# A change to a kernel

A Trainium2 kernel in Tile. Each change is traced through the code before it is run; then its result is given, and at the end why.

## The inputs

From the reference program:

~~~python
D_MODEL = 1024
BATCH = 1
SEQ = 1024
DEPTH = 2
GRID_W = 64
CTX_LEN = 256
A_WIDTH = D_MODEL // 4
A_GROUPS = 4
A_GDIM = A_WIDTH // A_GROUPS
CHUNK = 128
B_HEAD_DIM = 64
B_HEADS = (D_MODEL // 2) // B_HEAD_DIM
B_KV_HEADS = B_HEADS // 4
B_WIDTH = B_HEADS * B_HEAD_DIM
WINDOW = 128
BLOCK = 128
C_V_DIM = 64
C_QK_DIM = C_V_DIM // 2
C_HEADS = (D_MODEL // 4) // C_V_DIM
C_WIDTH = C_HEADS * C_V_DIM
Q_BLOCK = 128
MIX_WIDTH = A_WIDTH + B_WIDTH + C_WIDTH
PROJ_SIZES = (2 * A_WIDTH, B_WIDTH, B_KV_HEADS * B_HEAD_DIM, B_KV_HEADS * B_HEAD_DIM,
              C_HEADS * 2 * C_QK_DIM, C_HEADS * 2 * C_QK_DIM, C_WIDTH)
PROJ_WIDTH = sum(PROJ_SIZES)
D_FF = 256 * ((8 * D_MODEL // 3 + 255) // 256)
CONV_W = 3
ROPE_BASE = 10000.0
EPS = 1e-6
kernel_name = 'hybrid_parallel_heads_diffusion_trunk'
_drawn_inputs = setup_inputs
def setup_inputs(seed: int = 0) -> dict:
    key = jax.random.key(seed)
    ks = jax.random.split(key, 24)
    nrm = jax.random.normal
    f32 = jnp.float32
    L = DEPTH
    D = D_MODEL
    return {
        'x': nrm(ks[0], (BATCH, SEQ, D), f32),
        'c': nrm(ks[1], (BATCH, D), f32),
        'ctx': nrm(ks[2], (BATCH, CTX_LEN, D), f32),
        'c_ctx': nrm(ks[3], (D,), f32),
        'w_ada': nrm(ks[4], (L, D, 6 * D), f32) * (0.25 * D ** -0.5),
        'b_ada': nrm(ks[5], (L, 6 * D), f32) * 0.01,
        'norm1_g': 1.0 + 0.02 * nrm(ks[6], (L, D), f32),
        'norm2_g': 1.0 + 0.02 * nrm(ks[7], (L, D), f32),
        'w_in': nrm(ks[8], (L, D, PROJ_WIDTH), f32) * D ** -0.5,
        'a_ws': nrm(ks[9], (L, A_GROUPS, CHUNK, CHUNK), f32) * CHUNK ** -0.5,
        'a_bs': 1.0 + 0.02 * nrm(ks[10], (L, A_GROUPS, CHUNK), f32),
        'b_qnorm': 1.0 + 0.02 * nrm(ks[11], (L, B_HEAD_DIM), f32),
        'b_knorm': 1.0 + 0.02 * nrm(ks[12], (L, B_HEAD_DIM), f32),
        'b_sink': 0.5 * nrm(ks[13], (L, B_HEADS), f32),
        'c_qnorm': 1.0 + 0.02 * nrm(ks[14], (L, C_QK_DIM), f32),
        'c_knorm': 1.0 + 0.02 * nrm(ks[15], (L, C_QK_DIM), f32),
        'c_lam': 0.1 * nrm(ks[16], (L, 4, C_QK_DIM), f32),
        'c_subln': 1.0 + 0.02 * nrm(ks[17], (L, C_V_DIM), f32),
        'w_out': nrm(ks[18], (L, MIX_WIDTH, D), f32) * MIX_WIDTH ** -0.5,
        'w_up': nrm(ks[19], (L, D, 2 * D_FF), f32) * D ** -0.5,
        'conv_w': nrm(ks[20], (L, CONV_W, 1, 2 * D_FF), f32) * CONV_W ** -0.5,
        'conv_b': 0.01 * nrm(ks[21], (L, 2 * D_FF), f32),
        'w_down': nrm(ks[22], (L, D_FF, D), f32) * D_FF ** -0.5,
    }
def setup_inputs(seed=0):
    import zlib
    import numpy as np
    out = dict(_drawn_inputs(seed))
    spreads = {}
    factors = {'ctx': 3.442,
     'c_ctx': 2.785,
     'b_ada': 4.085,
     'norm1_g': 8.0,
     'norm2_g': 8.0,
     'a_bs': 8.0,
     'b_qnorm': 8.0,
     'b_knorm': 8.0,
     'b_sink': 8.0,
     'c_qnorm': 8.0,
     'c_knorm': 8.0,
     'c_lam': 8.0,
     'c_subln': 64.0,
     'conv_b': 8.0}
    for name, (base, spread) in spreads.items():
        noise = np.random.default_rng([zlib.crc32(name.encode()), seed]).standard_normal(out[name].shape)
        drawn = base * np.exp(spread * noise) if base else spread * noise
        out[name] = __import__('jax').numpy.asarray(drawn.astype(out[name].dtype))
    for name, factor in factors.items():
        out[name] = (out[name] * factor).astype(out[name].dtype)
    return out
~~~

## The kernel

This version passes the check below. Parts that the changes do not touch are left out, as marked.

~~~python
import math
from contextlib import ExitStack
import numpy as np
import concourse.bass as bass
import concourse.tile as tile
from concourse import mybir
from concourse._compat import with_exitstack
F32 = mybir.dt.float32
F32R = mybir.dt.float32r
BF16 = mybir.dt.bfloat16
AF = mybir.ActivationFunctionType
ALU = mybir.AluOpType
AX = mybir.AxisListType
PSUM = bass.MemoryType.PSUM
DRAM = bass.MemoryType.DRAM
HK = (16, 13, 20, 12)
WD = ("dddd", "dddd", "dddd", "dddd")
NE = ("d", "d", "d", "d", "d")
AD = "mmmmd"
AN = "am"
NF = (4, 4, 4, 4, 3, 3)
NH = (14, 20)
P = 128
D = 1024
KT = D // P
SEQ = 1024
LC = 256
NT = SEQ + LC
NLT = SEQ // P
DEPTH = 2
DFF = 2816
NFF = DFF // P
EPS = 1e-6
NEG = -1.0e30
CK, BK, CQ, BQ = 0, 256, 384, 640
NQK = 1152
KEYS = {"ck": (CK, 256, 32), "bk": (BK, 128, 64), "cq": (CQ, 256, 32), "bq": (BQ, 512, 64)}
TERMS = ((0, 0), (0, 1), (1, 0))
@with_exitstack
def trunk(ctx: ExitStack, tc: tile.TileContext, a: dict):
    nc = tc.nc
    act, dve, pool, pe, sp = nc.scalar, nc.vector, nc.gpsimd, nc.tensor, nc.sync
    def mkpool(name, bufs, side="left", space=None):
        kw = {"space": space} if space is not None else {}
        return tc.alloc_tile_pool(name=name, bufs=bufs, side=side, reuse_waits="tile", **kw)
    const = ctx.enter_context(tc.tile_pool(name="const", bufs=1))
    dram = ctx.enter_context(tc.tile_pool(name="dram", bufs=1, space=DRAM))
    wr = ctx.enter_context(tc.tile_pool(name="wr", bufs=3))
    ws = ctx.enter_context(tc.tile_pool(name="ws", bufs=3))
    sm = ctx.enter_context(tc.tile_pool(name="sm", bufs=4))
    cst = const.tile([P, 2 * P + 8], F32, name="cst")
# ... lines 52 to 55 left out
    cbf = const.tile([P, 3 * P], BF16, name="cbf")
    ident_bf, mask_l, mask_u = cbf[:, 0:P], cbf[:, P:2 * P], cbf[:, 2 * P:3 * P]
    NR = 42
    cols = const.tile([P, NR], F32, name="cols")
    bcol = const.tile([P, DEPTH, 48], F32, name="bcol")
    mods = const.tile([P, DEPTH, 48, 2], F32, name="mods")
    amod = const.tile([P, DEPTH, 2, KT, 2], F32, name="amod")
    cw = const.tile([P, DEPTH, 4, 2 * NFF], F32, name="cw")
    bsh = const.tile([P, DEPTH, 4], F32, name="bsh")
    sg = const.tile([P, DEPTH], F32, name="sg")
    nsink = const.tile([P, DEPTH, 8], F32, name="nsink")
    nlam = const.tile([P, DEPTH], F32, name="nlam")
    cpad = const.tile([P, KT, 32], F32, name="cpad")
    four = const.tile([P, 32], F32, name="four")
    st = {"wd": 0}
    wb = {"zs": 4, "sq": 3, "kn": 3, "st": 2}
    xh = const.tile([P, KT], F32, name="xh")
    hal = const.tile([P, 2, KT, 2], F32R, name="hal")
    x_s = dram.tile([P, KT, NT], F32, name="x_s")
    qk_s = {(L, cb): dram.tile([2, n, NT], F32, name=f"qk_s{cb}{L}") for L in range(DEPTH)
            for cb, n in ((3, 256), (2, 384), (1, 512))}
    vb_s = [dram.tile([P, NT // P, P], F32, name=f"vb_s{L}") for L in range(DEPTH)]
    vc_s = [dram.tile([P, 4, NT // P, 64], F32, name=f"vc_s{L}") for L in range(DEPTH)]
    o_s = [dram.tile([2, D, NT], F32, name=f"o_s{L}") for L in range(DEPTH)]
    tab_s = {(L, k): dram.tile([NT, 2, KEYS[k][2]], F32, name=f"tab_{k}{L}") for L in range(DEPTH) for k in KEYS}
    E_ = {'p': pool, 'd': dve}
    def bcast_row(ap1, n):
        return ap1.rearrange("(o n) -> o n", o=1).to_broadcast([P, n])
    def sub(eng, lo, src, hi):
        eng.tensor_tensor(out=lo, in0=src, in1=hi.bitcast(F32), op=ALU.subtract)
    def wunit(src, nk, ncol, ws=ws, eng=dve):
        raw = wr.tile([P, nk, ncol], F32, tag="raw", name="raw")
        sp.dma_start(out=raw, in_=src.rearrange("(k p) c -> p k c", p=P))
        hl = ws.tile([P, 2, nk, ncol], F32R, tag="ws", name="wsp")
        act.activation(out=hl[:, 0], in_=raw, func=AF.Copy)
        if eng is pool and nk * ncol > 256:
            for k in range(nk):
                sub(eng, hl[:, 1, k], raw[:, k], hl[:, 0, k])
        else:
            sub(eng, hl[:, 1], raw, hl[:, 0])
        return hl
    def mm3(ps, w, h, nk, stat_w=True, first=True, last=True):
        for k in range(nk):
            for q, (i, j) in enumerate(TERMS):
                s = first and k == 0 and q == 0
                e = last and k == nk - 1 and q == 2
                if stat_w:
                    pe.matmul(ps, w(i, k), h(j, k), start=s, stop=e)
                else:
                    pe.matmul(ps, h(i, k), w(j, k), start=s, stop=e)
    def mod_chunk(L, ch, mkps, mkpt, ev, mkraw):
        ps = mkps()
        for q in range(4):
            raw = mkraw()
            sp.dma_start(out=raw, in_=a["w_ada"][L, q * 256:q * 256 + 256, ch * 512:ch * 512 + 512]
                         .rearrange("(k p) c -> p k c", p=P))
            for i in range(2):
# ... lines 113 to 116 left out
        for c in range(4):
            pe.transpose(pt[:, c * P:c * P + P], ev[:, c * P:c * P + P], ident)
        md = mods[:, L, ch * 4:ch * 4 + 4, :]
        dve.tensor_reduce(out=md, in_=pt.rearrange("p (c j s) -> p c s j", j=4, s=32)[:, :, 0:2, :], axis=AX.X,
                          op=ALU.add)
        dve.tensor_tensor(out=md, in0=md, in1=bcol[:, L, ch * 4:ch * 4 + 4].unsqueeze(2).to_broadcast([P, 4, 2]),
                          op=ALU.add)
    def mod_wide(L, ch, ns, mkraw, mkacc, mktr):
        acc = [mkacc() for _ in range(ns)]
        for j in range(4):
            raw = mkraw()
            sp.dma_start(out=raw, in_=a["w_ada"][L, j * 256:j * 256 + 256, ch * 512:ch * 512 + 512]
                         .rearrange("(k p) c -> p k c", p=P))
            for k in range(2):
                for s in range(ns):
                    c1 = cpad[:, 2 * j + k, s:s + 1]
                    if j == 0 and k == 0:
                        act.activation(out=acc[s], in_=raw[:, k], func=AF.Identity, scale=c1)
                    else:
                        pr = mktr()
                        act.activation(out=pr, in_=raw[:, k], func=AF.Identity, scale=c1)
                        pool.tensor_tensor(out=acc[s], in0=acc[s], in1=pr, op=ALU.add)
        for s in range(ns):
            tr = mktr()
            dve.transpose(tr, acc[s])
            dve.tensor_reduce(out=st["modr"][:, :, ch, :, s].rearrange("p b m -> p m b"),
                              in_=tr.rearrange("p (m b j) -> p m b j", b=4, j=32), axis=AX.X, op=ALU.add)
    def mod_sum(L, c0, c1, ns, mkps):
        ps = mkps()
        n = (c1 - c0) * 4 * ns
        for b in range(4):
            pe.matmul(ps[32 * b:32 * b + 32, 0:n], four, st["modr"][:, b, c0:c1, :, 0:ns].rearrange("p c m s -> p (c m) s"),
                      start=True, stop=True)
        dve.tensor_tensor(out=mods[:, L, 4 * c0:4 * c1, 0:ns], in0=ps[:, 0:n].rearrange("p (c s) -> p c s", s=ns),
                          in1=bcol[:, L, 4 * c0:4 * c1].unsqueeze(2).to_broadcast([P, 4 * (c1 - c0), ns]), op=ALU.add)
    def mod_scale(L, which):
        g = cols[:, 16 * L + 8 * which:16 * L + 8 * which + 8]
        c0 = 8 + 24 * which
        for s in range(2 - L * which):
            dve.scalar_tensor_tensor(out=amod[:, L, which, :, s], in0=mods[:, L, c0:c0 + 8, s], scalar=1.0,
                                     in1=g, op0=ALU.add, op1=ALU.mult)
    def norm_front(src, mkps, mkbig, f=None, ss=None):
        ms = sm.tile([P, 2], F32, tag="nms", name="nms")
        if ss is None:
            sq = mkbig()
            act.activation(out=sq, in_=src, func=AF.Square)
            red = sm.tile([P, P], F32, tag="red", name="red", bufs=1)
            for w_ in (4, 2):
                dve.tensor_tensor(out=sq[:, 0:w_], in0=sq[:, 0:w_], in1=sq[:, w_:2 * w_], op=ALU.add)
            dve.tensor_tensor(out=red, in0=sq[:, 0], in1=sq[:, 1], op=ALU.add)
            ps = mkps()
            pe.transpose(ps[:, 0:P], red, ident)
            ss = ms[:, 0:1]
            dve.tensor_reduce(out=ss, in_=ps[:, 0:P], axis=AX.X, op=ALU.add)
        dve.tensor_scalar(out=ms[:, 1:2], in0=ss, scalar1=1.0 / D, scalar2=EPS, op0=ALU.mult, op1=ALU.add)
        rs = sm.tile([P, 1], F32, tag="nrs", name="nrs")
        pool.tensor_tensor(out=rs, in0=ms[:, 1:2], in1=mhalf[:, 0:1], op=ALU.pow)
        dg = sm.tile([P, P], F32, tag="dg", name="dg", bufs=2)
        dve.tensor_scalar(out=dg, in0=ident, scalar1=rs, scalar2=None, op0=ALU.mult)
        bc = mkps()
        pe.matmul(bc[:, 0:P], ones, dg, start=True, stop=True)
        f = mkbig() if f is None else f
        dve.tensor_tensor(out=f, in0=src, in1=bc[:, 0:P].unsqueeze(1).to_broadcast([P, KT, P]), op=ALU.mult)
        return f
    def norm_back(L, which, f, s, hi, lo, eng=pool, add='a'):
        for k in range(KT):
            sc, sh = amod[:, L, which, k, s:s + 1], mods[:, L, 24 * which + k, s:s + 1]
            if add == 'd' or (add == 'm' and k % 2):
                dve.tensor_scalar(out=f[:, k], in0=f[:, k], scalar1=sc, scalar2=sh, op0=ALU.mult, op1=ALU.add)
            else:
                act.activation(out=f[:, k], in_=f[:, k], func=AF.Identity, scale=sc, bias=sh)
        act.activation(out=hi, in_=f, func=AF.Copy)
        sub(eng, lo, f, hi)
    def norm_tile(L, which, src, s, hi, lo, mkps, mkbig, f=None, ss=None, eng=pool, add='a'):
        norm_back(L, which, norm_front(src, mkps, mkbig, f, ss), s, hi, lo, eng, add)
    def setup_c(ini, ips):
        cc = ini.tile([16, P], F32, name="cc")
        sp.dma_start(out=cc[0:8], in_=a["c"][0].rearrange("(k p) -> k p", p=P))
        sp.dma_start(out=cc[8:16], in_=a["c_ctx"].rearrange("(k p) -> k p", p=P))
        pr = ips()
        pe.transpose(pr[:, :16], cc, ident[:16, :16])
        th = ini.tile([P, 2, 16], F32, name="th")
        dve.tensor_copy(th[:, 0], pr[:, :16])
        act.activation(out=th[:, 1], in_=th[:, 0], func=AF.Tanh, scale=0.5)
        dve.scalar_tensor_tensor(out=th[:, 1], in0=th[:, 1], scalar=1.0, in1=th[:, 0], op0=ALU.add, op1=ALU.mult)
        dve.memset(cpad, 0.0)
        dve.tensor_reduce(out=four, in_=ident.rearrange("p (a i) -> p i a", i=32), axis=AX.X, op=ALU.add)
        for s in range(2):
            dve.tensor_scalar(out=cpad[:, :, s], in0=th[:, 1, 8 * s:8 * s + 8], scalar1=0.5, scalar2=None,
                              op0=ALU.mult)
        brow = ini.tile([96, P], F32, name="brow")
        sp.dma_start(out=brow, in_=a["b_ada"].rearrange("l (m p) -> (l m) p", p=P))
        pb = ips()
        pe.transpose(pb[:, :96], brow, ident[:96, :96])
        dve.tensor_copy(bcol, pb[:, :96].rearrange("p (l m) -> p l m", l=2))
    def setup(ini, ips):
        rows = ini.tile([NR, P], F32, name="rows")
        for L in range(DEPTH):
            sp.dma_start(out=rows[16 * L:16 * L + 8], in_=a["norm1_g"][L].rearrange("(k p) -> k p", p=P))
            sp.dma_start(out=rows[16 * L + 8:16 * L + 16], in_=a["norm2_g"][L].rearrange("(k p) -> k p", p=P))
            sp.dma_start(out=rows[32 + 4 * L:36 + 4 * L], in_=a["a_bs"][L])
            for h in range(2):
                sp.dma_start(out=rows[40 + L:41 + L, 64 * h:64 * h + 64], in_=a["c_subln"][L:L + 1, :])
        pr = ips()
        pe.transpose(pr[:, :NR], rows, ident[:NR, :NR])
        dve.tensor_copy(cols, pr[:, :NR])
    def load_wst(L, p, tag, mkp):
        wsr = p.tile([P, 512], F32, tag=tag, name="wsr", bufs=wb["zs"])
        sp.dma_start(out=wsr.rearrange("p (g q) -> p g q", g=4), in_=a["a_ws"][L].rearrange("g p q -> p g q"))
        pw = mkp()
        for g in range(4):
            pe.transpose(pw[:, g * P:g * P + P], wsr[:, g * P:g * P + P], ident)
        wst = st["wst"] = p.tile([P, 4, P], F32, tag="wst", name="wst", bufs=1)
        dve.tensor_copy(wst, pw.rearrange("p (g q) -> p g q", g=4))
    def setup2(ini, L, mkp):
        if L == 0:
            mk = ini.tile([P, 3 * P], F32, name="mk")
            sp.dma_start(out=mk, in_=a["k_mask"])
            dve.tensor_copy(cbf, mk)
            dve.tensor_scalar(out=bsh, in0=cols[:, 32:40].rearrange("p (l g) -> p l g", l=2), scalar1=0.5,
                              scalar2=None, op0=ALU.mult)
        for nm, d in (("c", 32), ("b", 64)):
            base = ini.tile([P, 2, NT // P, d], F32, tag=f"base{nm}", name="tbase")
            sp.dma_start(out=base, in_=a[f"k_rope_{nm}"].rearrange("(i p) c d -> p c i d", p=P))
            for w in "kq":
                gt = ini.tile([P, 2, d], F32, tag="gt", name="gt", bufs=2)
                sp.dma_start(out=gt[:, 0], in_=bcast_row(a[f"{nm}_{w}norm"][L], d))
                if w == "q":
                    dve.tensor_scalar(out=gt[:, 0], in0=gt[:, 0], scalar1=float(d) ** -0.5, scalar2=None,
                                      op0=ALU.mult)
                gg = gt.rearrange("p c (a b f) -> p c a b f", a=2, b=2)
                for b in range(2):
                    dve.tensor_copy(gg[:, 1, :, b, :], gg[:, 0, :, 1 - b, :])
                tb = ini.tile([P, 2, NT // P, d], F32, tag="tb", name="tb")
                for c in range(2):
                    E_["dp"[L]].tensor_tensor(out=tb[:, c], in0=base[:, c],
                                       in1=gt[:, c].unsqueeze(1).to_broadcast([P, NT // P, d]), op=ALU.mult)
                for c in range(2):
                    sp.dma_start(out=tab_s[L, nm + w][:, c].rearrange("(i p) d -> p i d", p=P), in_=tb[:, c])
        li = 0.8 - 0.6 * math.exp(-0.3 * L)
        dve.tensor_scalar(out=sg[:, L:L + 1], in0=cols[:, 40 + L:41 + L], scalar1=1.0 - li, scalar2=None,
                          op0=ALU.mult)
        snk = ini.tile([P, 8], F32, tag="snk", name="snk")
        sp.dma_start(out=snk, in_=bcast_row(a["b_sink"][L], 8))
        dve.tensor_scalar(out=nsink[:, L, :], in0=snk, scalar1=-1.0, scalar2=None, op0=ALU.mult)
        lp = ini.tile([P, 4, 32], F32, tag="lp", name="lp")
        sp.dma_start(out=lp, in_=bcast_row(a["c_lam"][L].rearrange("m d -> (m d)"), 128)
                     .rearrange("p (m d) -> p m d", m=4))
        pd = ini.tile([P, 2, 32], F32, tag="pd", name="pd")
        dve.tensor_tensor(out=pd, in0=lp[:, 0:4:2, :], in1=lp[:, 1:4:2, :], op=ALU.mult)
        sd = ini.tile([P, 2], F32, tag="sd", name="sd")
        dve.tensor_reduce(out=sd, in_=pd, axis=AX.X, op=ALU.add)
        act.activation(out=sd, in_=sd, func=AF.Exp)
        dve.scalar_tensor_tensor(out=nlam[:, L:L + 1], in0=sd[:, 1:2], scalar=-li, in1=sd[:, 0:1],
                                 op0=ALU.add, op1=ALU.subtract)
    def setup3(ini, L, mkp):
        cr = ini.tile([2 * NFF, 4, P], F32, tag="cr", name="cr")
        for j in range(3):
            sp.dma_start(out=cr[:, j, :], in_=a["conv_w"][L, j, 0].rearrange("(f p) -> f p", p=P))
        sp.dma_start(out=cr[:, 3, :], in_=a["conv_b"][L].rearrange("(f p) -> f p", p=P))
        pc = mkp()
        for j in range(4):
            pe.transpose(pc[:, j * 44:j * 44 + 44], cr[:, j, :], ident[:44, :44])
        dve.tensor_copy(cw[:, L], pc[:, :176].rearrange("p (j f) -> p j f", j=4))
        dve.tensor_scalar(out=cw[:, L, :, NFF:], in0=cw[:, L, :, NFF:], scalar1=0.5, scalar2=None, op0=ALU.mult)
    def load_x(i, wk, mkps):
        src = a["x"][0, i * P:i * P + P, :] if i < NLT else a["ctx"][0, (i - NLT) * P:(i - NLT) * P + P, :]
        xin = wk.tile([P, D], F32, tag="xin", name="xin")
        sp.dma_start(out=xin, in_=src)
        xc = wk.tile([P, KT, P], F32, tag="xc", name="xc", bufs=3)
        sq = wk.tile([P, D], F32, tag="nb", name="nb")
        ss = sm.tile([P, 1], F32, tag="xss", name="xss")
        act.activation(out=sq, in_=xin, func=AF.Square, accum_out=ss)
        for g in range(2):
            px = mkps()
            for k in range(4):
                kk = 4 * g + k
                pe.transpose(px[:, k * P:k * P + P], xin[:, kk * P:kk * P + P], ident)
            if g:
                dve.tensor_copy(xc[:, 4:8], px.rearrange("p (k t) -> p k t", k=4))
            else:
                act.activation(out=xc[:, 0:4], in_=px.rearrange("p (k t) -> p k t", k=4), func=AF.Copy)
        sp.dma_start(out=x_s[:, :, i * P:i * P + P], in_=xc)
        return xc, ss
    def reload_x(i, wk):
        xc = wk.tile([P, KT, P], F32, tag="xc", name="xc", bufs=1)
        sp.dma_start(out=xc, in_=x_s[:, :, i * P:i * P + P])
        return xc
    def rms_rope(L, zap, key, ti, wk, kn):
        _, n, d = KEYS[key]
        ns = n // d
        tb = wk.tile([P, 2, 64], F32, tag="tab", name="tab", bufs=2)
        sp.dma_start(out=tb[:, :, :d], in_=tab_s[L, key][ti * P:ti * P + P])
        sq = wk.tile([P, 512], F32, tag="sq", name="sq", bufs=wb["sq"])
        act.activation(out=sq[:, :n], in_=zap, func=AF.Square)
        ss = sm.tile([P, 2, 8], F32, tag="ss", name="ss")
# ... lines 313 to 315 left out
        rs = sm.tile([P, 8], F32, tag="rs", name="rs")
# ... lines 317 to 319 left out
        r2 = wk.tile([P, 512], F32, tag="sq", name="r2", bufs=wb["sq"])
# ... lines 321 to 330 left out
    def to_scratch(src, nct, wk, mkps, store):
        tp = mkps()
        for c in range(nct):
            pe.transpose(tp[:, c * P:c * P + P], src[:, c * P:c * P + P], ident)
        st = wk.tile([P, 2 * 512], F32R, tag="st", name="st", bufs=wb["st"])
        n = nct * P
        act.activation(out=st[:, 0:n], in_=tp[:, :n], func=AF.Copy)
        sub(dve, st[:, n:2 * n], tp[:, :n], st[:, 0:n])
        store(st[:, 0:2 * n].bitcast(F32).rearrange("p (h c t) -> p h c t", h=2, t=P))
    def to_qk(src, nct, L, cb, ti, wk, mkps):
        dst = qk_s[L, cb][:, 0:nct * P, ti * P:ti * P + P]
        def store(st):
            if nct * P == qk_s[L, cb].shape[1]:
                sp.dma_start(out=dst.rearrange("h (c p) t -> p (h c) t", p=P), in_=st.rearrange("p h c t -> p (h c) t"))
            else:
                sp.dma_start(out=dst.rearrange("h p t -> p h t"), in_=st[:, :, 0])
        to_scratch(src, nct, wk, mkps, store)
    def inproj_w(L, cb, wx):
        return [wunit(a["w_in"][L, u * 256:u * 256 + 256, cb * 512:cb * 512 + 512], 2, 512, wx if u == 3 else ws,
                      eng=E_[WD[st["wd"]][u]]) for u in range(4)]
    def inproj(L, cb, tiles, hts, wk, wx, mkz, mkps, ws_=None):
        last = L == DEPTH - 1
        ws_ = ws_ or inproj_w(L, cb, wx)
        for i in tiles:
            kvonly = last and i >= NLT
            if kvonly and cb < 2:
                continue
            n = 256 if (kvonly and cb == 2) else 512
            zs = wk.tile([P, 512], F32, tag="zs", name="zs", bufs=wb["zs"])
            z = mkz()
            mm3(z[:, :n], lambda j, k: ws_[k // 2][:, j, k % 2, 0:n], lambda j, k: hts[i][:, j, k, :], KT, stat_w=False)
            act.activation(out=zs[:, :n], in_=z[:, :n], func=AF.Copy)
            z = zs
            if cb == 3:
                sp.dma_start(out=vc_s[L][:, :, i, :], in_=z[:, 256:512].rearrange("p (n d) -> p n d", d=64))
                ko = wk.tile([P, 512], F32, tag="kn", name="ko", bufs=wb["kn"])
                rms_rope(L, z[:, 0:256], "ck", i, wk, ko[:, 0:256])
                to_qk(ko, 2, L, 3, i, wk, mkps)
            elif cb == 2:
                sp.dma_start(out=vb_s[L][:, i, :], in_=z[:, 128:256])
                ko = wk.tile([P, 512], F32, tag="kn", name="ko", bufs=wb["kn"])
# ... lines 372 to 377 left out
            elif cb == 1:
                ko = wk.tile([P, 512], F32, tag="kn", name="kn", bufs=wb["kn"])
                rms_rope(L, z, "bq", i, wk, ko)
                to_qk(ko, 4, L, 1, i, wk, mkps)
            else:
                x2 = wk.tile([P, 512], F32, tag="sq", name="x2", bufs=wb["sq"])
# ... lines 384 to 389 left out
                sv_ = wk.tile([P, 512], F32, tag="kn", name="sv_", bufs=wb["kn"])
                act.activation(out=sv_[:, :256], in_=g[:, 256:512], func=AF.Square)
                ss = sm.tile([P, 2, 8], F32, tag="ss", name="ss")
# ... lines 393 to 396 left out
                rs = sm.tile([P, 8], F32, tag="rs", name="rs")
# ... lines 398 to 410 left out
                def store(st):
                    for h in range(2):
                        sp.dma_start(out=o_s[L][h, 0:256, i * P:i * P + P].rearrange("(c p) t -> p c t", p=P),
                                     in_=st[:, h])
                to_scratch(g, 2, wk, mkps, store)
        return ws_
    EW, KB = 642, 3
    def negmax(neg, s_ap, init, acc):
        dve.tensor_scalar(out=neg, in0=s_ap, scalar1=-1.0, scalar2=init, op0=ALU.mult, op1=ALU.min, accum_out=acc)
    def attend(units):
        units[0][0]()
        for i, (_, scores) in enumerate(units):
            if i + 1 < len(units):
                units[i + 1][0]()
            scores()
    def units_b(L, tiles, at, mkS, mkT, mkO):
# ... lines 427 to 436 left out
        def unit(g):
            u = {}
            def load():
                if g == 0:
                    V = both["V"] = at.tile([P, 6, P], F32, tag="V", name="Vb", bufs=1)
# ... lines 442 to 444 left out
                K = u["K"] = [at.tile([P, NT], F32R, tag="K", name="Kb", bufs=KB) for _ in range(2)]
# ... lines 446 to 451 left out
                qp = at.tile([P, 4, 2 * P], F32R, tag="q", name="qb", bufs=1)
# ... lines 453 to 458 left out
            def scores():
                K, q = u["K"], u["q"]
                u["dg"] = dgs = [at.tile([P, 4, P], F32, tag="dgb", name="dgb", bufs=2) for _ in tiles]
                lss = [sm.tile([P, 4], F32, tag="ls", name="ls") for _ in tiles]
                for hp in range(2):
                    pp = []
                    for ti, n in enumerate(tiles):
# ... lines 466 to 469 left out
                        pb = at.tile([P, 2, EW], F32, tag="e", name="pb", bufs=4)
# ... lines 471 to 473 left out
                        for j in range(2):
                            hd = 4 * g + 2 * hp + j
                            dve.tensor_copy(pb[:, j, nk:nk + 1], nsink[:, L, hd:hd + 1])
                            nms.append(sm.tile([P, 2], F32, tag="nm", name="nm"))
                        for j in range(2 if nw else 0):
                            hd = 4 * g + 2 * hp + j
                            lhs = q[ti][:, 2 * hp + j, :]
                            S = mkS()
# ... lines 482 to 489 left out
                        S = mkS()
# ... lines 491 to 509 left out
            def outputs(hp, pp):
                V = both["V"]
# ... lines 512 to 515 left out
                for kk in range(max(len(x_[1]) for x_ in info) + 1):
                    tis = [ti for ti in range(nq) if kk < len(info[ti][1])]
                    new = None
                    if tis:
# ... lines 520 to 524 left out
                        PT = at.tile([P, 512], F32, tag="PT", name="PT", bufs=3)
# ... lines 526 to 544 left out
                ob = at.tile([P, 512], F32, tag="PT", name="ob", bufs=3)
                act.activation(out=ob[:np_], in_=po[:np_], func=AF.Copy)
                dve.tensor_tensor(out=ob[:np_], in0=bc[:np_], in1=ob[:np_], op=ALU.mult)
                st = [at.tile([P, 512], F32R, tag="PT", name="stb", bufs=3) for _ in range(2)]
# ... lines 549 to 557 left out
    def units_c(L, hd, groups, at, mkS, mkT, mkO):
# ... lines 559 to 563 left out
        def unit(gi, tiles):
            nq = len(tiles)
            u = {}
            def load():
                if gi == 0:
                    K = head["K"] = [at.tile([P, NT], F32R, tag="K", name="Kc", bufs=KB) for _ in range(2)]
# ... lines 570 to 574 left out
                    V = head["V"] = at.tile([P, NT // P, 64], F32, tag="V", name="Vc", bufs=1)
                    sp.dma_start(out=V[:, :nkt], in_=vc_s[L][:, hd, k0 // P:])
                q = u["q"] = at.tile([P, 2, 2 * P], F32R, tag="qc", name="qc", bufs=2)
# ... lines 578 to 584 left out
            def scores():
                K, q = head["K"], u["q"]
                l1 = u["l1"] = sm.tile([P, 2, 2], F32, tag="l1", name="l1")
                Ps = []
                for ti in range(nq):
                    es = []
                    for m in range(2):
                        nm = sm.tile([P, 3], F32, tag="nmc", name="nmc")
                        e = at.tile([P, 2 * EW], F32, tag="e", name="ec", bufs=4)
                        acc = 3.0e38
                        for c, o in enumerate(range(0, nk, 512)):
                            w_ = min(512, nk - o)
                            S = mkS()
# ... lines 598 to 603 left out
                    rho = sm.tile([P, 2], F32, tag="rho", name="rho")
# ... lines 605 to 611 left out
            def outputs(Ps):
                V = head["V"]
# ... lines 614 to 616 left out
                def pv():
                    q0 = ready.pop(0)
                    nb = min(4, nkt - q0)
                    for b in range(nb):
                        for ti in range(nq):
                            pe.matmul(po[64 * ti:64 * ti + 64, 0:P], V[:, q0 + b, :],
                                      PTs[q0, ti][:, b * P:b * P + P],
                                      start=(q0 + b == 0), stop=(q0 + b == nkt - 1))
                    return nb * 233.0
                for q0, ti in todo:
# ... lines 627 to 630 left out
                    PT = PTs[q0, ti] = at.tile([P, 512], F32, tag="PT", name="PT", bufs=3)
# ... lines 632 to 639 left out
                on = at.tile([P, P], F32, tag="on", name="on")
                act.activation(out=on[:nr], in_=po[:nr, 0:P], func=AF.Copy)
                tail(on)
            def tail(on):
# ... lines 644 to 647 left out
                oq = at.tile([P, P], F32, tag="on", name="oq")
                act.activation(out=oq[:, :nr], in_=tq[:, :nr], func=AF.Copy)
                tq = oq
                o2 = at.tile([P, P], F32, tag="on", name="o2")
                act.activation(out=o2[:, :nr], in_=tq[:, :nr], func=AF.Square)
                ss = sm.tile([P, 2], F32, tag="css", name="css")
                dve.tensor_reduce(out=ss[:, :nq], in_=o2[:, :nr].rearrange("p (s d) -> p s d", d=64), axis=AX.X,
                                  op=ALU.add)
                rl = sm.tile([P, 2], F32, tag="rl", name="rl")
# ... lines 657 to 661 left out
                rs = sm.tile([P, 2], F32, tag="crs", name="crs")
                pool.tensor_tensor(out=rs[:, :nq], in0=ss[:, :nq], in1=mhalf[:, :nq], op=ALU.pow)
                dve.tensor_tensor(out=rs[:, :nq], in0=rs[:, :nq], in1=rl[:, :nq], op=ALU.mult)
                o3 = at.tile([P, P], F32, tag="on", name="o3")
# ... lines 666 to 670 left out
                st = at.tile([P, 2, P], F32R, tag="stc", name="stc", bufs=1)
# ... lines 672 to 679 left out
        return [unit(gi, t) for gi, t in enumerate(groups)]
    def attn_b(L, tiles, at, mkS, mkT, mkO):
        attend(units_b(L, tiles, at, mkS, mkT, mkO))
    def attn_c(L, hd, groups, at, mkS, mkT, mkO):
        attend(units_c(L, hd, groups, at, mkS, mkT, mkO))
    def prep_loads(L, G, p):
        wd = G["W"]
        xg = p.tile([P, KT, wd], F32, tag="xg", name="xg", bufs=1)
        oT = p.tile([P, 2, KT, wd], F32R, tag="h", name="oT", bufs=1)
        def load(k):
            for (xc, n, pieces) in G["op"]:
                for (tok, o, m, s) in pieces:
                    for h in range(2):
                        sp.dma_start(out=oT[:, h, k:k + 2, xc + o:xc + o + m].bitcast(F32),
                                     in_=o_s[L][h, k * P:k * P + 2 * P, tok:tok + m].rearrange("(c p) t -> p c t", p=P))
        return xg, oT, [lambda k=k: load(k) for k in range(0, KT, 2)]
    def prep(L, G, p, mp, pl=None, lo=dve):
        wd = G["W"]
        xg, oT, loads = pl or prep_loads(L, G, p)
        while loads:
            loads.pop(0)()
        if G["xh"]:
            dve.tensor_copy(xg[:, :, 0], xh)
        for (xc, n, pieces) in G["op"]:
            for ct in range(KT):
                w = wunit(a["w_out"][L][:, ct * P:ct * P + P], KT, P, eng=lo)
                ps = mkz()
                mm3(ps[:, :n], lambda j, k: w[:, j, k, :], lambda j, k: oT[:, j, k, xc:xc + n], KT)
                for (tok, o, m, s) in pieces:
                    xs = xg[:, ct, xc + o:xc + o + m]
                    sp.dma_start(out=xs, in_=x_s[:, ct, tok:tok + m])
                    dve.scalar_tensor_tensor(out=xs, in0=ps[:, o:o + m], scalar=mods[:, L, 16 + ct, s:s + 1], in1=xs,
                                             op0=ALU.mult, op1=ALU.add)
        hT = p.tile([P, 2, KT, wd], F32R, tag="h", name="h2", bufs=1)
        if G["xh"]:
            dve.tensor_copy(hT[:, :, :, 0:2], hal.bitcast(F32))
        big = lambda: mp.tile([P, KT, P], F32, name="nb", tag="nb", bufs=2)
        for i, (xc, hc, s) in enumerate(G["norm"]):
            norm_tile(L, 1, xg[:, :, xc:xc + P], s, hT[:, 0, :, hc:hc + P], hT[:, 1, :, hc:hc + P], mkU, big,
                      add=AN[L])
        def halo():
            if G["halo"] is not None:
                hc, xc = G["halo"]
                dve.tensor_copy(hal, hT[:, :, :, hc:hc + 2].bitcast(F32))
                dve.tensor_copy(xh, xg[:, :, xc])
        return xg, hT, halo
    GB = 5
    def mlp(L, G, xg, hT, halo, mp, hook=lambda f: None, lo=dve):
# ... lines 728 to 733 left out
        WM = N + (N & 1)
        def up(f):
            t2 = []
            for half in range(2):
# ... lines 738 to 741 left out
                t = mp.tile([P, N + (N & 1)], F32, tag=f"t{half}", name="t")
# ... lines 743 to 757 left out
            th = mp.tile([P, N + (N & 1)], F32, tag="th", name="th", bufs=1)
# ... lines 759 to 761 left out
            g = mp.tile([P, 2, WM], F32R, tag="g", name="g", bufs=GB)
# ... lines 763 to 790 left out
    def finish(L, G, xg, mp):
        if L < DEPTH - 1:
            for ct in range(KT):
                for (tok, xc, n) in G["out"]:
                    sp.dma_start(out=x_s[:, ct, tok:tok + n], in_=xg[:, ct, xc:xc + n])
            return
        for (tok, xc, n) in G["out"]:
            for o in range(0, n, P):
                m = min(P, n - o)
                ot = mp.tile([P, KT, P], F32, name="ot", tag="nb", bufs=2)
                for g in range(2):
                    px = mkT()
                    for k in range(4):
                        pe.transpose(px[:m, k * P:k * P + P], xg[:, 4 * g + k, xc + o:xc + o + m], ident)
                    if g:
                        dve.tensor_copy(ot[:m, 4:8], px[:m].rearrange("p (k t) -> p k t", k=4))
                    else:
                        act.activation(out=ot[:m, 0:4], in_=px[:m].rearrange("p (k t) -> p k t", k=4), func=AF.Copy)
                m16 = m - m % 16
                for r0, r1 in ((0, m16), (m16, m)):
                    if r1 > r0:
                        sp.dma_start(out=a["out"][0, tok + o + r0:tok + o + r1, :],
                                     in_=ot[r0:r1].rearrange("p k t -> p (k t)"))
# ... lines 814 to 823 left out
    G1 = [dict(id="a", xh=False, W=256, op=[(0, 256, [(0, 0, 256, 0)])], norm=[(0, 0, 0), (128, 128, 0)],
               halo=(254, 255), segs=[(0, 256, [(0, 256, 0, 255, 0, 0)])], out=[(0, 0, 255)]),
          dict(id="b", xh=True, W=386, op=[(1, 384, [(256, 0, 384, 0)])], norm=nrm(3), halo=(384, 384),
               segs=[(0, 386, [(0, 386, 1, 385, 0, 0)])], out=[(255, 0, 384)]),
          dict(id="c", xh=True, W=386, op=[(1, 384, [(640, 0, 384, 0)])], norm=nrm(3), halo=None,
               segs=[(0, 386, [(0, 386, 1, 386, 0, 0)])], out=[(639, 0, 385)])]
# ... lines 830 to 834 left out
    mkS = lambda: psS.tile([P, 512], F32, tag="S", name="S")
    mkT = lambda: psT.tile([P, 512], F32, tag="T", name="T", bufs=2)
    mkU = lambda: psT.tile([P, 512], F32, tag="U", name="U")
    mkO = lambda: psA.tile([P, 512], F32, tag="O", name="O")
    zc = [0, False]
    def mkz():
        zc[0] += 1
        if zc[1] and zc[0] % 2:
            return psS.tile([P, 512], F32, tag="S", name="zS")
        return psD.tile([P, 512], F32, tag="z", name="z")
    def wide(on):
        zc[1] = on
    def norms(L, tiles, hts, hp, nwk, mk, at=None, pre=None, eng='p', add='a'):
        if at is not None:
            big = lambda: at.tile([P, 2 * EW], F32, tag="e", name="nb", bufs=4)[:, :D].rearrange(
                "p (k t) -> p k t", t=P)
        else:
            big = lambda: nwk.tile([P, KT, P], F32, tag="nb", name="nb", bufs=2 - L)
        def load(i):
            if L == 0:
                return load_x(i, nwk, mk)
            if at is None:
                return reload_x(i, nwk), None
            xc = big()
            sp.dma_start(out=xc, in_=x_s[:, :, i * P:i * P + P])
            return xc, None
        ahead = 1 - L
        q = pre or [load(i) for i in tiles[:ahead]]
        ahead = 2 if pre else ahead
        for n, i in enumerate(tiles):
            q += [load(j) for j in tiles[len(q):n + ahead + 1]]
            xc, ss = q[n]
            h = hp.tile([P, 2, KT, P], F32R, tag="h", name="h")
            if ss != "done":
                norm_front(xc, mk, big, xc, ss)
            norm_back(L, 0, xc, int(i >= NLT), h[:, 0], h[:, 1], E_[eng[n % len(eng)]], add[n % len(add)])
            hts[i] = h
    nwk = mkpool("nwk0", 2, "left")
    ini2 = mkpool("ini2", 1, "left")
    wx = mkpool("wx0", 1, "right")
    ini = mkpool("ini", 1, "right")
    setup_c(ini, mkU)
    def modwide(L, ch, ns, p):
        mod_wide(L, ch, ns, lambda: p.tile([P, 2, 512], F32, tag="mraw", name="mraw", bufs=3),
                 lambda: p.tile([P, 512], F32, tag="mev", name="mev", bufs=2),
                 lambda: p.tile([P, 512], F32, tag="mtr", name="mtr", bufs=2))
    def modset(L, chs, evp, evt, rawp, rawt, rawb, mkps, mkpt):
        for ch in chs:
            mod_chunk(L, ch, mkps, mkpt, evp.tile([P, 512], F32, tag=evt, name="mev", bufs=wb.get(evt, 1)),
                      lambda: rawp.tile([P, 2, 512], F32, tag=rawt, name="mraw", bufs=rawb))
    modset(0, (2,), ini, "mev", ini, "mraw", 16, mkz, mkU)
    setup(ini, mkU)
    def load_norm(i):
        xc, ss = load_x(i, nwk, mkT)
        norm_front(xc, mkT, None, xc, ss)
        return xc, "done"
    pre = [load_norm(i) for i in (8, 9)]
    modset(0, (3, 0, 1), ini, "mev", ini, "mraw", 16, mkz, mkU)
    mod_scale(0, 0)
    w3 = inproj_w(0, 3, wx)
    pre.append(load_norm(0))
    ini.release()
    hp = mkpool("h0", 8, "right")
    wk = mkpool("wk0", 2, "right")
    hts = {}
    def ipset(L, tiles, cbs, wk_=None, wx_=None, w=None):
        for cb in cbs:
            wl = inproj(L, cb, tiles, hts, wk_ or wk, wx_ or wx, mkz, mkU, w)
            w = None
        return wl
    al, be = (8, 9, 0, 1, 2), (3, 4, 5, 6, 7)
    norms(0, al, hts, hp, nwk, mkT, pre=pre, eng=NE[0], add=AD[0])
    setup2(ini2, 0, mkU)
    ipset(0, al, (3, 2), w=w3)
    setup3(ini2, 0, mkU)
    norms(0, be, hts, hp, nwk, mkT, eng=NE[1], add=AD[1])
    ini2.release()
    nwk.release()
    load_wst(0, wk, "zs", mkU)
    at = mkpool("at0", 2, "left")
    ipset(0, al, (1,))
    for hd in range(4):
        attn_c(0, hd, [(8, 9)], at, mkS, mkT, mkO)
    for t in ((8, 9), (0, 1)):
        attn_b(0, t, at, mkS, mkT, mkO)
    ipset(0, al, (0,))
    st["wd"] = 1
    ipset(0, be, (3, 2))
    for hd in range(4):
        attn_c(0, hd, [(0, 1)], at, mkS, mkT, mkO)
    ipset(0, be, (1,))
    modset(0, range(4, 8), wk, "kn", wr, "raw", 3, mkz, mkU)
    ipset(0, be, (0,))
    modset(0, range(8, 12), wk, "kn", wr, "raw", 3, mkz, mkU)
    mod_scale(0, 1)
    wk.release()
    hp.release()
    wx.release()
    def attn(L, tiles):
        for t in tiles:
            attn_b(L, t, at, mkS, mkT, mkO)
        for hd in range(4):
            attn_c(L, hd, tiles, at, mkS, mkT, mkO)
    def ahead(L, G, p, f, at_f, key):
        if f == at_f - 4:
            st["pl"] = prep_loads(L, G, p)
        if at_f - 4 <= f < at_f:
            st["pl"][2].pop(0)()
        if f == at_f:
            st[key] = prep(L, G, p, M, st["pl"])
    M = mkpool("M0", 2, "right")
    X2 = mkpool("X2", 1, "right")
    X1 = mkpool("X1", 1, "right")
    attn(0, [(2, 3)])
    x1 = prep(0, G0[0], X1, M)
    attn(0, [(4, 5), (6, 7)])
    def hook(f):
        ahead(0, G0[1], X2, f, HK[0], "x2")
    mlp(0, G0[0], *x1, M, hook, pool)
    finish(0, G0[0], x1[0], M)
    X1.release()
    at.release()
    X3 = mkpool("X3", 1, "left")
    ini = mkpool("mo0", 1, "right")
    modr = lambda: st.update(modr=ini.tile([P, 4, 12, 4, 2], F32, name="modr"))
    modr()
    def hook(f):
        ahead(0, G0[2], X3, f, HK[1], "x3")
        if f in (0, 3, 6, 9):
            modwide(1, f // 3, 2, ini)
    wide(True)
    mlp(0, G0[1], *st["x2"], M, hook)
    finish(0, G0[1], st["x2"][0], M)
    mod_sum(1, 0, 4, 2, mkU)
    ini.release()
    X2.release()
    M.release()
    M = mkpool("M1", 2, "left")
    hp = mkpool("h1", 4, "right")
    nwk = mkpool("nwk1", 2, "right")
    ini = mkpool("mo1", 1, "right")
    modr()
    hts = {}
    al, be = (8, 9, 0, 1), (2, 3, 4, 5, 6, 7)
    def hook(f):
        if f < 8:
            modwide(1, 4 + f, 1, ini)
        if f == 3:
            setup2(ini, 1, mkT)
            setup3(ini, 1, mkT)
        if f == NH[0]:
            mod_sum(1, 4, 12, 1, mkU)
            mod_scale(1, 0)
            mod_scale(1, 1)
            ini.release()
            st["wd"] = 2
            wb.update({k: 2 for k in wb})
            st["wk"] = mkpool("wk1", 2, "right")
            st["wx"] = mkpool("wx1", 1, "right")
            norms(1, al, hts, hp, nwk, mkT, eng=NE[2], add=AD[2])
        if f == NH[1]:
            ipset(1, al, (2,), st["wk"], st["wx"])
    mlp(0, G0[2], *st["x3"], M, hook)
    finish(0, G0[2], st["x3"][0], M)
    M.release()
    X3.release()
    wk, wx = st["wk"], st["wx"]
# ... lines 1002 to 1005 left out
    norms(1, be[:4], hts, hp2, nwk, mkT, at, eng=NE[3], add=AD[3])
    w = ipset(1, al, (3,))
    norms(1, be[4:], hts, hp, nwk, mkT, at, eng=NE[4], add=AD[4])
    ipset(1, be, (3, 2), w=w)
    wide(False)
    for hd in range(4):
        attn_c(1, hd, [(0, 1)], at, mkS, mkT, mkO)
    ipset(1, al[2:] + be, (1,))
    attn_b(1, (0, 1), at, mkS, mkT, mkO)
    ipset(1, al[2:] + be, (0,))
    hp2.release()
    wx.release()
    wk.release()
    nwk.release()
    hp.release()
    M = mkpool("M2", 2, "right")
    X2 = mkpool("X5", 1, "right")
    X1 = mkpool("X4", 1, "right")
    for t in A1[0]:
        attn_b(1, t, at, mkS, mkT, mkO)
    for hd in range(4):
        attn_c(1, hd, A1[0], at, mkS, mkT, mkO)
    x1 = prep(1, G1[0], X1, M)
# ... lines 1029 to 1032 left out
    def hook(f):
        ahead(1, G1[1], X2, f, HK[2], "x2")
    mlp(1, G1[0], *x1, M, hook, pool)
    finish(1, G1[0], x1[0], M)
    X1.release()
    at.release()
    X3 = mkpool("X6", 1, "left")
    def hook(f):
        ahead(1, G1[2], X3, f, HK[3], "x3")
    mlp(1, G1[1], *st["x2"], M, hook, pool)
    finish(1, G1[1], st["x2"][0], M)
    wide(True)
    mlp(1, G1[2], *st["x3"], M)
# ... lines 1046 to 1053 left out
_INS = ['x', 'c', 'ctx', 'c_ctx', 'w_ada', 'b_ada', 'norm1_g', 'norm2_g', 'w_in', 'a_ws', 'a_bs', 'b_qnorm',
        'b_knorm', 'b_sink', 'c_qnorm', 'c_knorm', 'c_lam', 'c_subln', 'w_out', 'w_up', 'conv_w', 'conv_b', 'w_down']
def _rope_table(d):
    rows = SEQ // 64
    row = np.repeat(np.arange(rows, dtype=np.float32), 64)
    col = np.tile(np.arange(64, dtype=np.float32), rows)
    nf = d // 4
    inv = np.float32(10000.0) ** (-np.arange(nf, dtype=np.float32) / np.float32(nf))
    ang = np.stack([row[:, None] * inv, col[:, None] * inv], axis=1).astype(np.float32)
    cos, sin = np.cos(ang), np.sin(ang)
    c = np.concatenate([np.stack([cos, cos], axis=2).reshape(SEQ, d), np.ones((LC, d))])
    s = np.concatenate([np.stack([-sin, sin], axis=2).reshape(SEQ, d), np.zeros((LC, d))])
    return np.ascontiguousarray(np.stack([c, s], axis=1).astype(np.float32))
def _constants():
    k = np.ones((P, 2 * P + 8), np.float32)
    i = np.arange(P)
    k[:, 0:P] = np.eye(P)
    k[:, 2 * P:] = -0.5
    m = np.zeros((P, 3 * P), np.float32)
    m[:, 0:P] = np.eye(P)
    m[:, P:2 * P] = np.where(i[None, :] >= i[:, None], 0.0, NEG)
    m[:, 2 * P:3 * P] = np.where(i[None, :] <= i[:, None], 0.0, NEG)
    return {"k_const": k, "k_mask": m, "k_rope_b": _rope_table(64), "k_rope_c": _rope_table(32)}
def kernel(**inputs):
# ... lines 1078 to 1083 left out
    for n, v in src.items():
        arrays[f"in_{n}_dram"] = v
        aps[n] = nc.dram_tensor(f"in_{n}_dram", v.shape, mybir.dt.from_np(v.dtype), kind="ExternalInput").ap()
    aps["out"] = nc.dram_tensor("out_0_dram", (1, SEQ, D), F32, kind="ExternalOutput").ap()
# ... lines 1088 to 1092 left out
~~~

## The check

Each version is built for the chip and then run in the instruction-level simulator with its race detector on. The run must end, and the outputs must be finite and agree with the reference within bounds. A version can fail by a data race, a semaphore race, a deadlock, NaN or inf, wrong values, a read of memory that it has not written, or a refusal by the build. The simulator fills memory that was never written with NaN and refuses most reads of bytes that still belong to an earlier tile. Tile gives a tile its slot at its first write; tiles of one tag take their slots in the order in which the code first writes them, while other ready work may be reordered; a deadlock over slots is found when the kernel is built. The race detector takes semaphore waits and drains, with what follows from them, as order. Queue order serves between TensorE's matmuls and transposes, except in the row-tile case below; on another engine it does not order a compute instruction's write after an earlier compute instruction's read, whatever the distance. It also counts as data races, when nothing orders them, two engines on one PSUM bank and 32-partition quadrant, reads included; two matmuls from different row tiles of one tiling mode into one bank and quadrant; and two Pool instructions in which different Q7 cores both read or both write the same 16 partitions, the cores being counted from each operand's start partition. A wait on an engine's compute instruction covers its earlier compute instructions. Most reads of SBUF or PSUM bytes last written under another tensor's name are refused, padding included.

## Change 1, to the kernel above

~~~diff
--- before.py
+++ after.py
@@ -123,7 +123,7 @@
                           op=ALU.add)
     def mod_wide(L, ch, ns, mkraw, mkacc, mktr):
         acc = [mkacc() for _ in range(ns)]
-        for j in range(4):
+        def quarter(j):
             raw = mkraw()
             sp.dma_start(out=raw, in_=a["w_ada"][L, j * 256:j * 256 + 256, ch * 512:ch * 512 + 512]
                          .rearrange("(k p) c -> p k c", p=P))
@@ -136,11 +136,14 @@
                         pr = mktr()
                         act.activation(out=pr, in_=raw[:, k], func=AF.Identity, scale=c1)
                         pool.tensor_tensor(out=acc[s], in0=acc[s], in1=pr, op=ALU.add)
-        for s in range(ns):
-            tr = mktr()
-            dve.transpose(tr, acc[s])
-            dve.tensor_reduce(out=st["modr"][:, :, ch, :, s].rearrange("p b m -> p m b"),
-                              in_=tr.rearrange("p (m b j) -> p m b j", b=4, j=32), axis=AX.X, op=ALU.add)
+            if j < 3:
+                return
+            for s in range(ns):
+                tr = mktr()
+                dve.transpose(tr, acc[s])
+                dve.tensor_reduce(out=st["modr"][:, :, ch, :, s].rearrange("p b m -> p m b"),
+                                  in_=tr.rearrange("p (m b j) -> p m b j", b=4, j=32), axis=AX.X, op=ALU.add)
+        return quarter
     def mod_sum(L, c0, c1, ns, mkps):
         ps = mkps()
         n = (c1 - c0) * 4 * ns
@@ -279,10 +282,13 @@
             pe.transpose(pc[:, j * 44:j * 44 + 44], cr[:, j, :], ident[:44, :44])
         dve.tensor_copy(cw[:, L], pc[:, :176].rearrange("p (j f) -> p j f", j=4))
         dve.tensor_scalar(out=cw[:, L, :, NFF:], in0=cw[:, L, :, NFF:], scalar1=0.5, scalar2=None, op0=ALU.mult)
-    def load_x(i, wk, mkps):
+    def fetch_x(i, wk):
         src = a["x"][0, i * P:i * P + P, :] if i < NLT else a["ctx"][0, (i - NLT) * P:(i - NLT) * P + P, :]
         xin = wk.tile([P, D], F32, tag="xin", name="xin")
         sp.dma_start(out=xin, in_=src)
+        return xin
+    def load_x(i, wk, mkps, xin=None):
+        xin = fetch_x(i, wk) if xin is None else xin
         xc = wk.tile([P, KT, P], F32, tag="xc", name="xc", bufs=3)
         sq = wk.tile([P, D], F32, tag="nb", name="nb")
         ss = sm.tile([P, 1], F32, tag="xss", name="xss")
@@ -348,10 +354,12 @@
     def inproj_w(L, cb, wx):
         return [wunit(a["w_in"][L, u * 256:u * 256 + 256, cb * 512:cb * 512 + 512], 2, 512, wx if u == 3 else ws,
                       eng=E_[WD[st["wd"]][u]]) for u in range(4)]
-    def inproj(L, cb, tiles, hts, wk, wx, mkz, mkps, ws_=None):
+    def inproj(L, cb, tiles, hts, wk, wx, mkz, mkps, ws_=None, between=None):
         last = L == DEPTH - 1
         ws_ = ws_ or inproj_w(L, cb, wx)
         for i in tiles:
+            if between:
+                between(i)
             kvonly = last and i >= NLT
             if kvonly and cb < 2:
                 continue
@@ -875,7 +883,7 @@
     ini = mkpool("ini", 1, "right")
     setup_c(ini, mkU)
     def modwide(L, ch, ns, p):
-        mod_wide(L, ch, ns, lambda: p.tile([P, 2, 512], F32, tag="mraw", name="mraw", bufs=3),
+        return mod_wide(L, ch, ns, lambda: p.tile([P, 2, 512], F32, tag="mraw", name="mraw", bufs=3),
                  lambda: p.tile([P, 512], F32, tag="mev", name="mev", bufs=2),
                  lambda: p.tile([P, 512], F32, tag="mtr", name="mtr", bufs=2))
     def modset(L, chs, evp, evt, rawp, rawt, rawb, mkps, mkpt):
@@ -884,28 +892,34 @@
                       lambda: rawp.tile([P, 2, 512], F32, tag=rawt, name="mraw", bufs=rawb))
     modset(0, (2,), ini, "mev", ini, "mraw", 16, mkz, mkU)
     setup(ini, mkU)
-    def load_norm(i):
-        xc, ss = load_x(i, nwk, mkT)
+    def load_norm(i, xin=None):
+        xc, ss = load_x(i, nwk, mkT, xin)
         norm_front(xc, mkT, None, xc, ss)
         return xc, "done"
     pre = [load_norm(i) for i in (8, 9)]
     modset(0, (3, 0, 1), ini, "mev", ini, "mraw", 16, mkz, mkU)
     mod_scale(0, 0)
     w3 = inproj_w(0, 3, wx)
-    pre.append(load_norm(0))
+    xins = [fetch_x(i, nwk) for i in (0, 1)]
     ini.release()
     hp = mkpool("h0", 8, "right")
     wk = mkpool("wk0", 2, "right")
     hts = {}
-    def ipset(L, tiles, cbs, wk_=None, wx_=None, w=None):
+    def ipset(L, tiles, cbs, wk_=None, wx_=None, w=None, between=None):
         for cb in cbs:
-            wl = inproj(L, cb, tiles, hts, wk_ or wk, wx_ or wx, mkz, mkU, w)
+            wl = inproj(L, cb, tiles, hts, wk_ or wk, wx_ or wx, mkz, mkU, w, between)
             w = None
         return wl
     al, be = (8, 9, 0, 1, 2), (3, 4, 5, 6, 7)
-    norms(0, al, hts, hp, nwk, mkT, pre=pre, eng=NE[0], add=AD[0])
+    norms(0, al[:2], hts, hp, nwk, mkT, pre=pre, eng=NE[0], add=AD[0])
+    def between(i):
+        n = al.index(i) + 2
+        if n < len(al):
+            j = al[n]
+            norms(0, (j,), hts, hp, nwk, mkT, pre=[load_norm(j, xins.pop(0) if xins else None)], eng=NE[0], add=AD[0])
     setup2(ini2, 0, mkU)
-    ipset(0, al, (3, 2), w=w3)
+    ipset(0, al, (3,), w=w3, between=between)
+    ipset(0, al, (2,))
     setup3(ini2, 0, mkU)
     norms(0, be, hts, hp, nwk, mkT, eng=NE[1], add=AD[1])
     ini2.release()
@@ -945,9 +959,8 @@
     M = mkpool("M0", 2, "right")
     X2 = mkpool("X2", 1, "right")
     X1 = mkpool("X1", 1, "right")
-    attn(0, [(2, 3)])
     x1 = prep(0, G0[0], X1, M)
-    attn(0, [(4, 5), (6, 7)])
+    attn(0, [(2, 3), (4, 5), (6, 7)])
     def hook(f):
         ahead(0, G0[1], X2, f, HK[0], "x2")
     mlp(0, G0[0], *x1, M, hook, pool)
@@ -960,8 +973,10 @@
     modr()
     def hook(f):
         ahead(0, G0[2], X3, f, HK[1], "x3")
-        if f in (0, 3, 6, 9):
-            modwide(1, f // 3, 2, ini)
+        if f < 16:
+            if f % 4 == 0:
+                st["q"] = modwide(1, f // 4, 2, ini)
+            st["q"](f % 4)
     wide(True)
     mlp(0, G0[1], *st["x2"], M, hook)
     finish(0, G0[1], st["x2"][0], M)
@@ -977,8 +992,10 @@
     hts = {}
     al, be = (8, 9, 0, 1), (2, 3, 4, 5, 6, 7)
     def hook(f):
-        if f < 8:
-            modwide(1, 4 + f, 1, ini)
+        for n in range(32 * f // 14, 32 * (f + 1) // 14 if f < 14 else 0):
+            if n % 4 == 0:
+                st["q"] = modwide(1, 4 + n // 4, 1, ini)
+            st["q"](n % 4)
         if f == 3:
             setup2(ini, 1, mkT)
             setup3(ini, 1, mkT)
@@ -1021,11 +1038,11 @@
     M = mkpool("M2", 2, "right")
     X2 = mkpool("X5", 1, "right")
     X1 = mkpool("X4", 1, "right")
+    x1 = prep(1, G1[0], X1, M)
     for t in A1[0]:
         attn_b(1, t, at, mkS, mkT, mkO)
     for hd in range(4):
         attn_c(1, hd, A1[0], at, mkS, mkT, mkO)
-    x1 = prep(1, G1[0], X1, M)
     for t in A1[1]:
         attn_b(1, t, at, mkS, mkT, mkO)
     for hd in range(4):
~~~

### Trace

1. Hunks in order.
- `mod_wide`: the loop over `j` becomes closure `quarter(j)`, and the transpose and reduce run only at `j == 3`. Tags mraw (3 slots), mev (2), mtr (2), and `st["modr"]`.
- `load_x` is split into `fetch_x` and the rest; tag xin (nwk0, 2 slots).
- `inproj` and `ipset` gain `between`.
- `modwide` returns the closure.
- `load_norm` takes `xin`. Tiles 0 and 1 are fetched before `ini.release()`. `norms` for tiles 0, 1 and 2 moves into the first `ipset`; tags xc, nb, h, T.
- `prep(0, G0[0], ...)` moves before `attn(0, [(2, 3)])`; it reads `o_s[0]` and `x_s`.
- Two hooks spread the quarters over `f`, using `st["q"]`.
- `prep(1, G1[0], ...)` moves before the `A1[0]` attention; it reads `o_s[1]`.

2. Are the closure's variables right? `L, ch, ns, acc` and the three makers are arguments or locals of one `mod_wide` call, so each returned `quarter` has its own. `acc = [mkacc() ...]` is called at creation, but a slot is given at first write, which is `act.activation(out=acc[s], ... )` at `j == 0 and k == 0`.
With ns=2 the first trip writes acc[0] and acc[1] at k=0. At k=1 two mtr tiles are written and added by Pool. In quarters 1 and 2, each k adds two products. Quarter 3 does the same, then takes mtr for each `s`, transposes and reduces. Chunk 1's acc tiles are first written after chunk 0's last reader in code order. Two mev slots suffice, and no later tile of the tag is needed to free an earlier one. The order within each tag is unchanged, so no slot cycle arises.

3. Does the first hook reach every quarter? `if f < 16`: f=0 creates chunk 0 and runs quarter 0; f=1, 2, 3 run quarters 1 to 3. f=7 ends chunk 1; f=12 creates chunk 3; f=15 runs its quarter 3. The calling lines in `mlp` are left out, but the unchanged `ahead` pops one load at each of four successive f values and tests equalities up to f=20. A call per f is therefore what the printed code relies on. `mod_sum(1, 0, 4, 2, mkU)` follows `mlp`, so all four chunks of `modr` are written for both s. `ini.release()` comes after that.

4. Does the second hook finish before its sum? The conditional binds to the stop argument only. f=0: range(0, 2), n=0 and 1. f=1: range(2, 4). f=6: range(13, 16), ending chunk 7. f=7: range(16, 18), starting chunk 8. f=13: 32*13//14 = 29 up to 32, n=29, 30, 31, ending chunk 11. f=14: range(32, 0), empty. Adjacent ranges share their ends, so n covers 0 to 31 once. `if f == NH[0]` is f=14, where `mod_sum(1, 4, 12, 1, mkU)` reads chunks 4 to 11, s=0 only, all written. `ini.release()` follows in the same call with no later quarter. `setup2` and `setup3` at f=3 use other tags of that pool.
Could `st["q"]` be overwritten? Printed keys are wd, wst, modr, pl, x2, x3, wk, wx and the new q. No clash is printed.

5. Early fetch. xin has two slots; tiles 8 and 9 used them. `xins = [fetch_x(i, nwk) for i in (0, 1)]` writes after the readers of 8 and 9, which are Square and the transposes and need nothing later. nwk0 is a left pool, so `ini.release()`, on the right, does not touch it. nwk0 lies beneath ini2 and is released after it; both releases follow the interleaved norms.

6. Does `norms(0, al[:2], ..., pre=pre)` do two tiles exactly? `pre` holds 2 entries. `tiles[:1]` is not loaded, because `pre or` short-circuits. ahead=2; n=0 slices `tiles[2:3]` of a two-tuple, empty; n=1 likewise. `ss == "done"` skips the front, so `norm_back` fills `hts[8]` and `hts[9]`.

7. Is each h tile present before its matmul? In cb=3:
- i=8: al.index=0, n=2, j=0; xins gives tile 0; `hts[0]` is made.
- i=9: n=3, j=1; second xins entry; `hts[1]`.
- i=0: n=4, j=2; xins is empty, so `load_norm(2, None)` fetches; `hts[2]`.
- i=1 and i=2: n=5 and 6, nothing.
`hts[i]` is read in `mm3` after these calls, each at least one trip ahead. cb=2 is a separate `ipset` without `between`, so nothing is normed twice. `al` is rebound only much later, after the last call of this `between`.
The single-tile `norms((j,), pre=[...])` slices `tiles[1:3]`, empty. `norm_front(xc, mkT, None, xc, ss)` never calls the None maker: ss is an AP and f is given. `amod` for which=0 was written by `mod_scale(0, 0)`, and `mods[:, 0, 0..7]` by chunks 0 and 1.

8. T has 2: px, px, bc per tile, each evacuated by an instruction already issued. h has 8, and the first five tiles need no reuse; the be tiles follow in the same order as before, with 6 and 7 waiting for readers in `ipset(0, al, (0,))`. Those readers do not depend on tiles 6 and 7. `rms_rope` is partly left out, but its printed sm tags ss and rs differ from xss, nms, nrs and dg. No cycle is found.

9. Layer 1 `prep` moved up: are its bytes written? `G1[0]` has `op=[(0, 256, [(0, 0, 256, 0)])]`, so `prep_loads` reads `o_s[1][h, ..., 0:256]` for all 1024 rows. Group A rows 0:256 come from `ipset(1, al[2:] + be, (0,))`, with tiles 0 and 1 included. B rows come from `attn_b(1, (0, 1), ...)`, C rows from `attn_c(1, hd, [(0, 1)], ...)`; all precede. The norm entries (0, 0, 0) and (128, 128, 0) stay within 256. `x_s` tokens 0 to 255 came from `finish` of the layer-0 groups, all before. The `A1[0]` work is not needed here.

10. Layer 0 `prep` moved up: does `G0[0]` need tiles 2 or 3? Its definition is in left-out lines 814 to 823. Attention for (8, 9) and (0, 1) is complete before, including B, C and group A for all tiles. If `G0[0]` covers context plus tokens 0 to 255, N is 512, exactly one PSUM bank. The printed G1 splits latents as 256, 384, 384, with the first group stopping at 256. Nothing printed asks for tokens from 256 on, but this rests on unseen lines. If it did, `o_s[0]` would be read unwritten. `mod_scale(0, 1)` is already done, and chunks 4 and 5 supply the gate.

11. Does moving the preps create a slot or space cycle? M, X2 and X1 were already allocated before the moved attention, with `at` alive in both orders, so no sum changes. `prep` uses wr, ws, X1, M, z, U; printed attention allocations use at, S, T, O and other sm tags. Released right-hand pools wait on projections, which wait on no later attention. No cycle.

12. New operands: none of the moved instructions changes engine, dtype, memory or shape, so legality is unaltered. Tile supplies the waits for the moved accesses, DRAM tiles included.

13. Weighing. No fault is established. The riskiest new access is the early read of `o_s[0]` by `prep(0, G0[0], ...)`, whose range is unseen; its layer-1 twin is closed by `op=[(0, 256, [(0, 0, 256, 0)])]`. Next is `hts[i]` in the interleaved projection, closed by `n = al.index(i) + 2`, and then the quarter schedule, closed by 32*14//14 = 32 before f=14. The forecast is a pass, with the remaining doubt on an unwritten read in layer 0.

Verdict before the run: it passes the check (chance of passing: 87 in 100).

### Result

The version passed the check.

## Why change 1 passed

A near version produced NaN or inf:

~~~text
NonfiniteError: tab_ck0_98 has 8192 nan elements, 100%
~~~

From that version to this one:

~~~diff
--- before.py
+++ after.py
@@ -124,5 +124,5 @@
     def mod_wide(L, ch, ns, mkraw, mkacc, mktr):
         acc = [mkacc() for _ in range(ns)]
-        for j in range(4):
+        def quarter(j):
             raw = mkraw()
             sp.dma_start(out=raw, in_=a["w_ada"][L, j * 256:j * 256 + 256, ch * 512:ch * 512 + 512]
@@ -137,9 +137,12 @@
                         act.activation(out=pr, in_=raw[:, k], func=AF.Identity, scale=c1)
                         pool.tensor_tensor(out=acc[s], in0=acc[s], in1=pr, op=ALU.add)
-        for s in range(ns):
-            tr = mktr()
-            dve.transpose(tr, acc[s])
-            dve.tensor_reduce(out=st["modr"][:, :, ch, :, s].rearrange("p b m -> p m b"),
-                              in_=tr.rearrange("p (m b j) -> p m b j", b=4, j=32), axis=AX.X, op=ALU.add)
+            if j < 3:
+                return
+            for s in range(ns):
+                tr = mktr()
+                dve.transpose(tr, acc[s])
+                dve.tensor_reduce(out=st["modr"][:, :, ch, :, s].rearrange("p b m -> p m b"),
+                                  in_=tr.rearrange("p (m b j) -> p m b j", b=4, j=32), axis=AX.X, op=ALU.add)
+        return quarter
     def mod_sum(L, c0, c1, ns, mkps):
         ps = mkps()
@@ -881,5 +884,5 @@
     setup_c(ini, mkU)
     def modwide(L, ch, ns, p):
-        mod_wide(L, ch, ns, lambda: p.tile([P, 2, 512], F32, tag="mraw", name="mraw", bufs=3),
+        return mod_wide(L, ch, ns, lambda: p.tile([P, 2, 512], F32, tag="mraw", name="mraw", bufs=3),
                  lambda: p.tile([P, 512], F32, tag="mev", name="mev", bufs=2),
                  lambda: p.tile([P, 512], F32, tag="mtr", name="mtr", bufs=2))
@@ -915,6 +918,6 @@
             j = al[n]
             norms(0, (j,), hts, hp, nwk, mkT, pre=[load_norm(j, xins.pop(0) if xins else None)], eng=NE[0], add=AD[0])
+    setup2(ini2, 0, mkU)
     ipset(0, al, (3,), w=w3, between=between)
-    setup2(ini2, 0, mkU)
     ipset(0, al, (2,))
     setup3(ini2, 0, mkU)
@@ -971,6 +974,8 @@
     def hook(f):
         ahead(0, G0[2], X3, f, HK[1], "x3")
-        if f in (0, 3, 6, 9):
-            modwide(1, f // 3, 2, ini)
+        if f < 16:
+            if f % 4 == 0:
+                st["q"] = modwide(1, f // 4, 2, ini)
+            st["q"](f % 4)
     wide(True)
     mlp(0, G0[1], *st["x2"], M, hook)
@@ -988,6 +993,8 @@
     al, be = (8, 9, 0, 1), (2, 3, 4, 5, 6, 7)
     def hook(f):
-        if f < 8:
-            modwide(1, 4 + f, 1, ini)
+        for n in range(32 * f // 14, 32 * (f + 1) // 14 if f < 14 else 0):
+            if n % 4 == 0:
+                st["q"] = modwide(1, 4 + n // 4, 1, ini)
+            st["q"](n % 4)
         if f == 3:
             setup2(ini, 1, mkT)
~~~

The projection of column block 3 could most easily have broken, because the change splits it from block 2. For `cb == 3` the code calls `rms_rope(L, z[:, 0:256], "ck", i, wk, ko[:, 0:256])`. That function loads `tab_s[L, key][ti * P:ti * P + P]` from DRAM. The only printed writer of that table is `setup2`, through its DMA into `tab_s[L, nm + w][:, c]`.

The passing version keeps `setup2(ini2, 0, mkU)` before `ipset(0, al, (3,), w=w3, between=between)`, so every load follows its store in the code and Tile orders the pair.

The near version put `setup2` between the block 3 and block 2 projections. Its loads then came first in the code, and there was no earlier write to depend on. The message names `tab_ck0`, the layer 0 `ck` table. Its 8192 elements are 128 × 2 × 32, one token tile's rows, all NaN, which is what the simulator puts in memory never written.

The deciding rule is that a read traced before its only write gets no edge from it. With the code order and the checker's NaN fill, it gives the message shown. The quarter schedules also hold: f 0 to 15 runs 16 quarters, and n 0 to 31 runs 32 before `NH[0]` = 14.

On a chip. No chip run of this version is shown, and a pass in the simulator leaves that open.

The trace in hindsight. Steps 2 to 4 and 6 to 7 recount correctly and close the quarter loops and the `hts[i]` order. The trace missed the riskiest neighbour: it never asked whether `tab_s[0, "ck"]` is written before the split `ipset(0, al, (3,), ...)` reads it, so its final ranking left out the place where the near version failed.

Step 10 rested on the left-out `G0`. Step 9's claim that the layer-0 groups store tokens 0 to 255 rested on it too. Step 3 relied on unseen hook calls in `mlp`. The pass settles in the simulator that the early `prep` calls read no unwritten `o_s` and that all quarters run, and at the build that no slot cycle arises.

To carry over. When a projection loop is split and work is interleaved into it, list every DRAM scratch table its callees load, and check that the setup call storing each table still stands before the first such load.
